# A change to a kernel

A Trainium2 kernel in raw Bass. Each change is traced through the code before it is run; then its result is given, and at the end why.

## The inputs

From the reference program:

~~~python
D_MODEL = 1024
BATCH = 1
SEQ = 256
DEPTH = 1
GRID_W = 64
CTX_LEN = 256
EPS = 1e-6
ROPE_THETA = 10000.0
Q_BLOCK = 128
DIFF_HEADS = 4
DIFF_HEAD_DIM = 64
DIFF_V_DIM = 2 * DIFF_HEAD_DIM
DIFF_WIDTH = DIFF_HEADS * DIFF_V_DIM
DIFF_SCALE = DIFF_HEAD_DIM ** -0.5
MLA_HEADS = 4
MLA_NOPE = 128
MLA_ROPE = 64
MLA_V = 128
MLA_Q_RANK = 256
MLA_KV_RANK = 128
MLA_WIDTH = MLA_HEADS * MLA_V
MLA_SCALE = (MLA_NOPE + MLA_ROPE) ** -0.5
MIX_WIDTH = DIFF_WIDTH + MLA_WIDTH
ROPE_PAIRS = DIFF_HEAD_DIM // 4
IN_SPLITS = (DIFF_HEADS * 2 * DIFF_HEAD_DIM,
             DIFF_HEADS * 2 * DIFF_HEAD_DIM,
             DIFF_HEADS * DIFF_V_DIM,
             MLA_Q_RANK,
             MLA_KV_RANK,
             MLA_ROPE)
IN_COLS = sum(IN_SPLITS)
N_EXPERTS = 32
TOP_K = 4
D_FF = 1024
SWIGLU_LIMIT = 7.0
SWIGLU_ALPHA = 1.702
MOE_BLOCK = 128
PLE_DIM = 256
MIX_WIDTH_2 = D_MODEL
POOL_WIDTH = MIX_WIDTH_2 // 2
POOL_WINDOWS = (2, 4, 8, 16)
N_POOL_GROUPS = len(POOL_WINDOWS)
def setup_inputs(seed=0):
    out = dict(first_inputs(seed))
    for name, value in second_inputs(seed + 1).items():
        if name != "x":
            out[name + "_2"] = value
    return out
def setup_inputs(seed=0):
    import zlib
    import numpy as np
    out = dict(_drawn_inputs(seed))
    spreads = {}
    factors = {'attn_norm_w': 3.856,
     'q_norm_w': 8.0,
     'kv_norm_w': 8.0,
     'lambda_q1': 4.064,
     'lambda_q2': 64.0,
     'lambda_k2': 3.886,
     'subln_w': 12.773,
     'router_b': 26.702,
     'b1': 28.535,
     'b2': 35.641,
     'attn_sinks_2': 5.295,
     'ln1_b_2': 2.892,
     'ln2_b_2': 3.158,
     'b_ple_gate_2': 8.0,
     'ffn_norm_w': 4.26}
    for name, (base, spread) in spreads.items():
        noise = np.random.default_rng([zlib.crc32(name.encode()), seed]).standard_normal(out[name].shape)
        drawn = base * np.exp(spread * noise) if base else spread * noise
        out[name] = __import__('jax').numpy.asarray(drawn.astype(out[name].dtype))
    for name, factor in factors.items():
        out[name] = (out[name] * factor).astype(out[name].dtype)
    return out
~~~

## The kernel

This version passes the check below. Parts that the changes do not touch are left out, as marked.

~~~python
from contextlib import ExitStack
import concourse.bass as bass
from concourse import mybir
F32 = mybir.dt.float32
F32R = mybir.dt.float32r
I32 = mybir.dt.int32
U32 = mybir.dt.uint32
ALU = mybir.AluOpType
ACT = mybir.ActivationFunctionType
AX = mybir.AxisListType.X
P = 128
D = 1024
KD = D // P
T = 256
NT = T // P
# ... lines 16 to 24 left out
E = 32
# ... lines 26 to 35 left out
QH, KVH, HD = 8, 2, 64
SLOPES = [2.0 ** (-8.0 * (h + 1) / QH) for h in range(QH)]
SLOTS = 12
SLOT = 2048
# ... lines 40 to 119 left out
for _what, _u in skewed_order(len(UNITS)):
    if _what == "score":
        FRONT_TILES += [f"s{_u}_{c}" for c in range(2 if UNITS[_u][0] == "d" else 1)]
    elif _what != "mix":
        FRONT_TILES.append(f"{'pT' if _what == 'turn' else 'av'}{_u}")
    if _what == "value" and _u == 3:
        FRONT_TILES += ["ada1", "ada2"] + [f"bc{n}" for n in range(8)]
# ... lines 127 to 133 stand in the diff
BACK_TILES += ["in0_0", "in1_0", "kT", "qT0", "qT1"]
SECOND_TILES = []
for _what, _u in second_order(len(UNITS2)):
# ... lines 137 to 143 left out
def place_tiles():
    held, at = [0] * 8, {}
    def put(name, bank):
        at[name] = (bank, held[bank])
        held[bank] += 1
    for part in (FRONT_TILES, BACK_TILES):
        for n, name in enumerate(part):
# ... lines 151 to 153 left out
    for n, name in enumerate(SECOND_TILES):
# ... lines 155 to 157 left out
    for n, name in enumerate([f"wide{t}_{c}" for t in range(NT) for c in range(2)]):
# ... lines 159 to 168 left out
def build(nc, a, out):
    with ExitStack() as ctx:
# ... lines 171 to 181 left out
        def sem(name):
            if name not in sems:
                sems[name] = ctx.enter_context(nc.semaphore(name))
                count[name] = 0
            return sems[name]
        banks = [ctx.enter_context(nc.psum_tensor(f"bank{i}", [P, 512], F32)) for i in range(8)]
        ring = sb("ring", [P, SLOTS, SLOT])
        ident = sb("ident", [P, P])
        ones = sb("ones", [P, P])
        xc = sb("xc", [P, 4, D])
        xn = sb("xn", [P, 4, D])
# ... lines 193 to 205 left out
        sq = sb("sq", [P, D])
# ... lines 207 to 213 left out
        dkT = xc[:, 0:2, :].rearrange("p a (h k) -> p (a h) k", h=2)
        dqT = sb("dqT", [P, H, T])
# ... lines 216 to 225 left out
        psum_sum = sb("psum_sum", [P, len(UNITS), 8])
        o = dk[:].rearrange("p (t a) c -> p t (a c)", t=NT)
        mixT = hT[:, 0:4, :].rearrange("p k (a t) -> p (k a) t", a=2)
# ... lines 229 to 235 stand in the diff
        rb = sb("rb", [1, E])
        logit = sb("logit", [P, NT, E])
        top = sb("top", [P, NT, 8])
# ... lines 239 to 268 left out
        final_w, ln1g, ln1b, gf = (bc[:, n, :] for n in range(4))
        ln2g, ln2b = xc[:, 0, :], xc[:, 1, :]
        bands = hT[:, 4:8, :].rearrange("p g (k t) -> p g k t", k=NT)
        w_pool = cq[:].rearrange("p t (g c) -> p (t g) c", g=2)
        p_tok = ckv[:].rearrange("p (t a) c -> p t (a c)", t=NT)
        neg_dist = kr[:, 0:2, :, :].rearrange("p t a c -> p (t a c)")
        sinks = kr[:, 2, 0, 0:QH]
        b_gate = dv[:, 0:2, :].rearrange("p t c -> p (t c)")
        x2 = xc[:, 2:4, :]
# ... lines 278 to 282 left out
        k2T = sq[:, 0:KVH * T].rearrange("p (h t) -> p h t", h=KVH)
# ... lines 284 to 326 left out
        def full(name):
            return sem(f"bank_full{tile_at[name][0]}")
# ... lines 329 to 332 left out
        def bank(name):
            return banks[tile_at[name][0]]
        def claim(pe, name):
            if use(name):
                pe.wait_ge(drained(name), use(name))
            return bank(name)
        def take(eng, name):
            eng.wait_ge(full(name), use(name) + 1)
            return bank(name)
        def wait_read(eng, name):
            eng.wait_ge(drained(name), use(name) + 1)
        def stepper(eng, link):
            def step(ins, name=None, tile=None, wait=True):
                if tile is not None:
                    s, v = drained(tile), use(tile) + 1
                else:
                    s = sem(name or link)
                    count[name or link] += 1
                    v = count[name or link]
                ins.then_inc(s, 1)
                if wait:
                    eng.wait_ge(s, v)
# ... lines 355 to 396 left out
        def round_weights(act, n):
# ... lines 398 to 401 left out
            act.activation(hi_of(n).bitcast(F32R), slot(chunk)[:, cols], ACT.Copy).then_inc(sem("w_rounded"), 1)
# ... lines 403 to 435 left out
        def load_chunk(sp, chunk):
            src, cols, parts = source(*chunk)
            dst = slot(chunk)[:, cols]
            if parts:
                dst = dst.rearrange("p (k n) -> p k n", k=parts)
# ... lines 441 to 445 left out
            sp.dma_start(dst, src).then_inc(sem(f"landed{SLOT_OF[chunk]}"), 16)
# ... lines 447 to 463 left out
        def load_most(eng):
            wait_read(eng, "rank")
            return eng.value_load(most_i[0:1, 0:1], min_val=0, max_val=T)
        def pair_loads(sp, n, pair, which):
            for i, (kind, k, second) in enumerate(PAIR_BLOCKS):
                expert = pair * 2 + second
                if kind == "w1":
                    src = a["w1"][0, expert, k * 2 * P:(k + 1) * 2 * P, :].rearrange("(p r) n -> p (r n)", p=P)
                else:
                    src = a["w2"][0, expert, k * 4 * P:(k + 1) * 4 * P, :].rearrange("(p r) n -> p (r n)", p=P)
# ... lines 474 to 492 left out
        def gather(pe, n, which, y_read):
# ... lines 494 to 496 left out
            for k in range(KD):
                if y_read is None and k % 4 == 0:
                    pe.wait_ge(sem("hf_done"), 3 + k // 4)
# ... lines 500 to 580 left out
        def act_rest(act, n, which):
# ... lines 582 to 587 left out
            act.activation(selgT, banks[SHARE_BANK][:, 0:T], ACT.Copy).then_inc(moe("share_read", which), 1)
# ... lines 589 to 594 left out
        def dve_pair(dve, n, pair, which):
# ... lines 596 to 610 left out
            for half in range(2):
# ... lines 612 to 614 left out
                dve.scalar_tensor_tensor(out=us[:, cols], in0=us[:, cols], scalar=1.0, in1=gs[:, cols],
                                         op0=ALU.add, op1=ALU.mult).then_inc(moe("up_gate", which), 1)
# ... lines 617 to 628 left out
            for q in range(4):
# ... lines 630 to 632 left out
                dve.tensor_tensor(x2[:, t, cols], x2[:, t, cols], banks[MIX_BANKS[c]][:], ALU.add)\
# ... lines 634 to 636 left out
        def _(sp):
            sp.dma_start(xc[:, 0:2, :], a["ctx"][0].rearrange("(t p) d -> p t d", p=P)).then_inc(sem("ctx_in"), 16)
            sp.dma_start(xc[:, 2:4, :], a["x"][0].rearrange("(t p) d -> p t d", p=P)).then_inc(sem("x_in"), 16)
# ... lines 640 to 646 left out
            for n, (t, lo, hi) in enumerate(GATES):
# ... lines 648 to 651 left out
        def _(pool):
            step = stepper(pool, "pool_link")
            step(pool.memset(ident[:], 0.0))
            step(pool.affine_select(out=ident[:], in_=ident[:], compare_op=ALU.not_equal, fill=1.0, base=0,
                                    pattern=[[-1, P]], channel_multiplier=1), "consts")
            step(pool.memset(ones[:], 1.0), "consts")
            step(pool.memset(cT[:], 0.0), "consts")
            step(pool.memset(mrows[:], 0.0), "consts")
            step(pool.tensor_scalar(not_first, ident[:, 0:1], -1.0, 1.0, ALU.mult, ALU.add), "consts")
            def load_biases(t):
                for i in range(2):
                    src = a["b_ada"][0, t * SLOT:(t + 1) * SLOT].rearrange("(q n) -> q n", q=4)
                    pool.dma_start(mrows[i:97 + i:32, t, :], src).then_inc(sem("bada_in" if t else "bada0_in"), 16)
            load_biases(0)
            pool.dma_start(rb[:], a["router_b"]).then_inc(sem("router_in"), 16)
            wait_read(pool, "modT")
            for n, name in enumerate(("lambda_q1", "lambda_k1", "lambda_q2", "lambda_k2")):
                pool.dma_start(lamv[:, n, :], a[name].broadcast_to([P, 64])).then_inc(sem("lam_in"), 16)
# ... lines 670 to 676 left out
            pool.dma_start(rw, a["router_w"][0].rearrange("(k p) e -> p k e", p=P)).then_inc(sem("router_in"), 16)
# ... lines 678 to 680 left out
            step(pool.iota(iota_i, pattern=[[1, CAP]], base=0, channel_multiplier=0), "iota_done")
            for at in (0, E):
                step(pool.iota(ahead_i[at:at + E, :], pattern=[[-1, 2], [0, CAP]], base=0, channel_multiplier=1), "iota_done")
# ... lines 684 to 704 stand in the diff
            for h in range(QH):
                step(pool.tensor_scalar(slopes[:, h, :].bitcast(F32R), ident[:], SLOPES[h], None, ALU.mult), "consts")
            pool.wait_ge(sem("mix_in"), 80)
            for blk in range(NT):
                w = (blk + 1) * P
                of = slice(1, w) if blk else slice(1, P + 1)
                ends = masks[blk][:, 0:1] if blk else masks[blk][:, 0:P + 2:P + 1]
                step(pool.tensor_scalar(ends.bitcast(F32R), ident[:, 0:1] if blk else ident[:, 0:2], 0.0, None, ALU.mult),
                     "consts")
                step(pool.tensor_scalar(masks[blk][:, of].bitcast(F32R), neg_dist[:, 1:w] if blk else neg_dist[:, P:2 * P],
                                        1.0, None, ALU.mult), "consts")
            step(pool.tensor_scalar(ones_r[:].bitcast(F32R), ones[:], 1.0, None, ALU.mult), "consts")
            step(pool.tensor_scalar(sink_hi[:].bitcast(F32R), sinks, 1.0, None, ALU.mult), "consts")
            step(pool.tensor_tensor(sink_parts[:, 1, :], sinks, sink_hi[:], ALU.subtract), "consts")
            for i, part in enumerate((sink_hi[:], sink_parts[:, 1, :])):
                step(pool.tensor_tensor(sink_parts[:, i, :], part, ident[:, i:i + 1].broadcast_to([P, QH]), ALU.mult), "consts")
            step(pool.tensor_tensor(sink_rows[:, :, 0].bitcast(F32R), sink_parts[:, 0, :], sink_parts[:, 1, :], ALU.add), "consts")
            step(pool.tensor_scalar(sink_rows[:, :, 1].bitcast(F32R), sinks, 0.0, None, ALU.mult), "consts")
            for n in SPLIT_BY_POOL[:AHEAD]:
                rest_of_weights(pool, n)
            pool.wait_ge(sem("moe_used"), 1)
            pool.dma_start(ln2g, a["ln2_g_2"].broadcast_to([P, D])).then_inc(sem("norm2_in"), 16)
            pool.dma_start(ln2b, a["ln2_b_2"].broadcast_to([P, D])).then_inc(sem("norm2_in"), 16)
            pool.dma_start(b_gate, a["b_ple_gate_2"].broadcast_to([P, D])).then_inc(sem("b_gate_in"), 16)
            for n in SPLIT_BY_POOL[AHEAD:]:
                rest_of_weights(pool, n)
        @block.scalar
        def _(act):
            step = stepper(act, "act_link")
            def load(dst, src, name, inc=16):
                act.dma_start(dst, src).then_inc(sem(name), 16)
# ... lines 736 to 745 left out
            for t in range(4):
                if t == 2:
                    act.wait_ge(sem("x_in"), 16)
                step(act.activation(sq[:], xc[:, t, :], ACT.Square, accum_out=stat[:, t:t + 1]), "ss_done")
            act.wait_ge(sem("ms_done"), 1)
            step(act.activation(stat[:, 8:12], stat[:, 4:8], ACT.Sqrt), "root_done")
            for k in range(KD):
                b = take(act, f"hT{k}")
                step(act.activation(hT[:, k, :], b[:], ACT.Copy), tile=f"hT{k}")
            for k in range(SPLIT_FROM, KD):
# ... lines 756 to 758 left out
                step(act.activation(in_hi(k, 0, IN_COLS).bitcast(F32R), slot(("w_in", k))[:, 0:IN_COLS], ACT.Copy),
# ... lines 760 to 763 left out
                step(act.activation(tok_hi[:, k, :].bitcast(F32R), hT[:, k, :], ACT.Copy), "in_rounded", wait=False)
            for k in range(SPLIT_FROM):
                for lo, hi in HALVES if k == 0 else [(0, IN_COLS)]:
                    step(act.activation(in_hi(k, lo, hi).bitcast(F32R), slot(("w_in", k))[:, lo:hi], ACT.Copy), "in_rounded",
                         wait=False)
                step(act.activation(tok_hi[:, k, :].bitcast(F32R), hT[:, k, :], ACT.Copy), "in_rounded", wait=False)
            act.wait_ge(sem("lam_sums"), 1)
            step(act.activation(lam[:, 2:4], lam[:, 0:2], ACT.Exp), "lam_exp")
            for t in range(4):
                if t == 2:
                    act.wait_ge(sem("ms_done"), 2)
                    step(act.activation(stat[:, 24:30], stat[:, 18:24], ACT.Sqrt), "root_done")
                if t < 2:
                    step(act.activation(dk[:, t, :], take(act, f"proj{t}_1")[:], ACT.Copy), tile=f"proj{t}_1")
                step(act.activation(dv[:, t, :], take(act, f"proj{t}_2")[:], ACT.Copy), tile=f"proj{t}_2")
            for h in range(H):
                b = take(act, f"dkT{h}")
                step(act.activation(dkT[:, h, :], b[:], ACT.Copy), tile=f"dkT{h}")
            for j in range(2):
                b = take(act, f"dqT{j}")
                step(act.activation(dqT[:, 2 * j:2 * j + 2, :], b[:].rearrange("p (h t) -> p h t", h=2),
                                    ACT.Copy, scale=DIFF_SCALE), tile=f"dqT{j}")
            for j in range(2):
                b = take(act, f"qnope{j}")
                if j == 0:
                    act.wait_ge(full("proj3_2"), use("proj3_2") + 1)
                    load(bc[:, 2, :], a["ffn_norm_w"].broadcast_to([P, D]), "ffnw_in")
                step(act.activation(qnT[:, 2 * j:2 * j + 2, :], b[:].rearrange("p (h t) -> p h t", h=2),
                                    ACT.Copy, scale=MLA_SCALE), tile=f"qnope{j}")
            act.wait_ge(full("proj3_2"), use("proj3_2") + 1)
            for h in range(H):
                b = take(act, f"knope{h}")
                step(act.activation(knT[:, h, :], b[:], ACT.Copy), tile=f"knope{h}")
            for what, u in skewed_order(len(UNITS)):
# ... lines 798 to 806 left out
                elif what == "turn":
# ... lines 808 to 810 left out
                    step(act.activation(probT[:, u % 2, :], b[:], ACT.Copy), tile=f"pT{u}")
                elif what == "value" and u == 5:
                    b = take(act, "columns")
                    step(act.activation(columns[:], b[:, 0:2 * KD].rearrange("p (n k) -> p n k", n=2), ACT.Copy), tile="columns")
                elif what == "value" and u == 9:
                    act.wait_ge(sem("ms_done"), 3)
                    step(act.activation(stat[:, 48:56], stat[:, 40:48], ACT.Sqrt), "root_done")
            for j in (2, 3):
                b = take(act, f"mixT{j}")
                step(act.activation(mixT[:, 2 * j:2 * j + 2, :], b[:].rearrange("p (k t) -> p k t", k=2), ACT.Copy),
                     tile=f"mixT{j}")
            act.wait_ge(sem("x1_done"), 2)
            step(act.activation(xn[:, 0, :], xc[:, 2, :], ACT.Square, accum_out=stat[:, 0:1]), "ss2_done")
            act.wait_ge(sem("ms_done"), 4)
            step(act.activation(stat[:, 4:5], stat[:, 2:3], ACT.Sqrt), "root_done")
            def residual_turned(t, j):
                b = take(act, f"x1T{t}_{j}")
                step(act.activation(x1T[:, 4 * j:4 * j + 4, t * P:(t + 1) * P], b[:].rearrange("p (k t) -> p k t", k=4),
# ... lines 829 to 836 stand in the diff
                                    accum_out=stat[:, 8 + n:9 + n]), "ss2_done")
                residual_turned(1, n)
            act.wait_ge(sem("ms_done"), 5)
# ... lines 840 to 846 left out
            for rows, raw in ((b1rows, b1raw), (b2rows, b2raw)):
                step(act.activation(rows[:].bitcast(F32R), raw, ACT.Copy), "bias_rounded", wait=False)
# ... lines 849 to 871 left out
                act.wait_ge(sem("ms_done"), 6 + t)
                step(act.activation(stat[:, 4 + t:5 + t], stat[:, 2 + t:3 + t], ACT.Sqrt), "root_done")
            def transposed(name, dst, k, scale=1.0):
                b = take(act, name)
                step(act.activation(dst, b[:].rearrange("p (k t) -> p k t", k=k), ACT.Copy, scale=scale), tile=name)
            def rounded(name, dst, k=2):
                b = take(act, name)
                step(act.activation(dst.bitcast(F32R), b[:].rearrange("p (k t) -> p k t", k=k), ACT.Copy), "tile_rounded",
# ... lines 880 to 924 left out
                act.wait_ge(sem("ms_done"), 8 + t)
# ... lines 926 to 947 left out
                act.wait_ge(sem("ms_done"), 10 + t)
# ... lines 949 to 958 left out
        def _(dve):
# ... lines 960 to 967 left out
            step(V.tensor_scalar(stat[:, 4:8], stat[:, 0:4], 1.0 / D, EPS, ALU.mult, ALU.add), "ms_done")
# ... lines 969 to 1060 left out
            step(V.tensor_scalar(stat[:, 22:24], stat[:, 16:18], 1.0 / Q_RANK, EPS, ALU.mult, ALU.add), "ms_done")
# ... lines 1062 to 1087 left out
            for what, u in skewed_order(len(UNITS)):
# ... lines 1089 to 1119 left out
                    step(V.tensor_scalar(stat[:, 40:48], stat[:, 32:40], 1.0 / P, EPS, ALU.mult, ALU.add), "ms_done")
# ... lines 1121 to 1128 left out
                if what == "value" and u == 3:
# ... lines 1130 to 1133 left out
                    for n in range(8):
                        b = take(dve, f"bc{n}")
                        dst = bc[:, n // 2, (n % 2) * 512:(n % 2) * 512 + 512]
# ... lines 1137 to 1158 left out
            for t in range(NT):
# ... lines 1160 to 1163 left out
                    step(V.tensor_tensor(xc[:, 2 + t, cols], xc[:, 2 + t, cols], sq[:, 0:512], ALU.add), "x1_done")
# ... lines 1165 to 1169 left out
                step(V.tensor_scalar(stat[:, 2 + t:3 + t], stat[:, t:t + 1], 1.0 / D, EPS, ALU.mult, ALU.add), "ms_done")
# ... lines 1171 to 1174 left out
                if t == 0:
                    for n in range(2):
# ... lines 1177 to 1179 left out
                        step(V.tensor_tensor(by_twos(hf[:, 0, cols], True), by_twos(sq[:, 0:512]), by_twos(bc[:, 1, cols]),
                                             ALU.add), "hf_done")
# ... lines 1182 to 1186 left out
                    wait_read(dve, "router_shift")
                choose(t)
            def second_rows(half):
                for n in (2 * half, 2 * half + 1):
                    cols = slice(n * 256, n * 256 + 256)
                    step(V.scalar_tensor_tensor(out=hf[:, 1, cols].rearrange("p (r s) -> p r s", r=2),
                                                in0=x1_scaled[:, cols].rearrange("p (s r) -> p r s", r=2), scalar=stat[:, 7:8],
                                                in1=bc[:, 1, cols].rearrange("p (s r) -> p r s", r=2),
                                                op0=ALU.mult, op1=ALU.add), "hf_done" if n % 2 else None)
            second_rows(0)
            b = take(dve, "rank")
            step(V.scalar_tensor_tensor(out=slots[:, :, 0:E], in0=b[:, 0:NT * E].rearrange("p (t e) -> p t e", t=NT),
                                        scalar=1.0, in1=chosen[:], op0=ALU.add, op1=ALU.mult))
            step(V.tensor_scalar(slots[:, :, 0:E], slots[:, :, 0:E], -1.0, None, ALU.add))
# ... lines 1201 to 1203 left out
            step(V.tensor_copy(most_i[:], most[:, 0:1]), tile="rank")
            dve.wait_ge(sem("topx_done"), NT)
            step(V.reciprocal(topx[:, :, 2:3], topx[:, :, 1:2]))
            step(V.tensor_tensor(gate4[:], topx[:, :, 4:8], topx[:, :, 2:3].broadcast_to([P, NT, TOP_K]), ALU.mult))
            step(V.tensor_tensor(hot, hot, gate4[:].unsqueeze(3).broadcast_to([P, NT, TOP_K, E]), ALU.mult))
            step(V.tensor_reduce(gates[:, :, 0:E], hot.rearrange("p t k e -> p t e k"), AX, ALU.add))
# ... lines 1210 to 1214 left out
            for n, (rows, raw) in enumerate(((b1rows, b1raw), (b2rows, b2raw))):
# ... lines 1216 to 1223 left out
            with dve.If(most_dve > CAP):
                with dve.Fori(1, ROUNDS) as r:
                    with dve.If(most_dve > r * CAP):
                        V.tensor_scalar(iota_s, iota_s, float(CAP), None, ALU.add).then_inc(moe("next_round", OVER), 1)
                        with dve.Fori(0, PAIRS) as pair:
                            n = (r - 1) * PAIRS + pair
                            dve.wait_ge(moe("next_round", OVER), r)
                            select(dve, n, pair, OVER)
                            dve_pair(dve, n, pair, OVER)
                V.memset(stat[:, 60:61], 0.0).then_inc(sem("over_done"), 1)
            dve.wait_ge(sem("norm_in"), 48)
            for t in range(NT):
                dve.wait_ge(sem("ss3_done"), t + 1)
                step(V.tensor_scalar(stat[:, 2 + t:3 + t], stat[:, t:t + 1], 1.0 / D, EPS, ALU.mult, ALU.add), "ms_done")
                dve.wait_ge(sem("root_done"), 6 + t)
                step(V.reciprocal(stat[:, 6 + t:7 + t], stat[:, 4 + t:5 + t]))
                for half in range(2):
                    cols = slice(half * 512, half * 512 + 512)
                    step(V.scalar_tensor_tensor(out=x2[:, t, cols], in0=x2[:, t, cols], scalar=stat[:, 6 + t:7 + t],
                                                in1=final_w[:, cols], op0=ALU.mult, op1=ALU.mult), "x2_done", wait=False)
            def rest_of(name, dst, hi, k=2):
# ... lines 1245 to 1247 left out
                step(V.tensor_tensor(dst.bitcast(F32R), b[:].rearrange("p (k t) -> p k t", k=k), hi, ALU.subtract),
# ... lines 1249 to 1264 left out
            for what, u in second_order(len(UNITS2)):
# ... lines 1266 to 1273 left out
                elif what == "turn":
# ... lines 1275 to 1278 left out
                elif what == "pool_out":
                    for j in range(2):
                        b = take(dve, f"py{j}")
                        for i in range(2):
                            g = 2 * j + i
                            src = b[:, i * T:(i + 1) * T]
                            step(V.tensor_scalar(x_hi[:, g, :].bitcast(F32R), src, vecT[:, 12 + g:13 + g], None, ALU.mult))
                            step(V.scalar_tensor_tensor(out=x_lo[:, g, :].bitcast(F32R), in0=src, scalar=vecT[:, 12 + g:13 + g],
                                                        in1=x_hi[:, g, :], op0=ALU.mult, op1=ALU.subtract),
                                 tile=f"py{j}" if i else None)
                elif what == "value":
# ... lines 1290 to 1293 left out
                    step(V.tensor_tensor(o2[:, blk, h * P:(h + 1) * P].rearrange("p (i c) -> p i c", i=2),
                                         b[:, 0:P].rearrange("p (i c) -> p i c", i=2),
                                         soft[:, u, 14:16].unsqueeze(2).broadcast_to([P, 2, HD]), ALU.mult),
# ... lines 1297 to 1299 left out
                elif what == "half":
# ... lines 1301 to 1303 left out
            def layer_norm(t, tiles, at, root, g, b_, done):
                for c in range(2):
                    cols = slice(c * 512, c * 512 + 512)
                    bk = take(dve, f"{tiles}{t}_{c}")
                    step(V.scalar_tensor_tensor(out=x2[:, t, cols], in0=x2[:, t, cols], scalar=DEEPNORM, in1=bk[:],
                                                op0=ALU.mult, op1=ALU.add), tile=f"{tiles}{t}_{c}")
                    step(V.bn_stats(bn[:, t, c, :], x2[:, t, cols]))
                step(V.bn_aggr(stat[:, 40 + 2 * t:42 + 2 * t], bn[:, t, :, :].rearrange("p c s -> p (c s)")))
                step(V.tensor_scalar(stat[:, at + t:at + t + 1], stat[:, 41 + 2 * t:42 + 2 * t], LN_EPS, None, ALU.add),
                     "ms_done")
                for c in range(2):
                    cols = slice(c * 512, c * 512 + 512)
                    step(V.scalar_tensor_tensor(out=x2[:, t, cols], in0=x2[:, t, cols], scalar=stat[:, 40 + 2 * t:41 + 2 * t],
                                                in1=g[:, cols], op0=ALU.subtract, op1=ALU.mult))
                    if c == 0:
                        dve.wait_ge(sem("root_done"), root + t)
                        step(V.reciprocal(stat[:, at + 8 + t:at + 9 + t], stat[:, at + 4 + t:at + 5 + t]))
                    step(V.scalar_tensor_tensor(out=x2[:, t, cols], in0=x2[:, t, cols], scalar=stat[:, at + 8 + t:at + 9 + t],
                                                in1=b_[:, cols], op0=ALU.mult, op1=ALU.add), done)
            layer_norm(0, "wo2", 12, 8, ln1g, ln1b, "h1_done")
            layer_norm(1, "wo2", 12, 8, ln1g, ln1b, "h1_done")
            for t in range(NT):
                for j in range(2):
                    of = (slice(None), slice(4 * j, 4 * j + 4), slice(t * P, (t + 1) * P))
                    rest_of(f"h1T{t}_{j}", h_lo[of], x_hi[of], 4)
            for n in (FIRST_FF + 1, FIRST_FF + 2):
# ... lines 1330 to 1346 left out
            for n in range(6):
                if n < 3:
                    t, c = divmod(n, 2)
                    b = take(dve, f"gate{t}_{c}")
                    step(V.tensor_tensor(gate_z[:, n, :], b[:], b_gate[:, c * 512:(c + 1) * 512], ALU.add), "gate_in",
                         wait=False)
                if n >= 1:
# ... lines 1354 to 1357 left out
                    step(V.tensor_tensor(x2[:, t, lo:hi], x2[:, t, lo:hi], z, ALU.add), "out_done")
        @block.tensor
        def _(pe):
            def mm(out_, lhsT, rhs, first, last):
                return pe.matmul(out_, lhsT, rhs, start=first, stop=last, skip_group_check=True)
            def mm3(out_, lhsT, rhs, first, last):
                (ah, al), (bh, bl) = lhsT, rhs
                mm(out_, ah, bh, first, False)
                mm(out_, ah, bl, False, False)
                return mm(out_, al, bh, False, last)
# ... lines 1368 to 1371 left out
            pe.transpose(b[:, 0:16], small[0:16, :], ident[0:16, 0:16]).then_inc(full("cT"), 1)
            def ada(t, ks=range(KD)):
                name = f"ada{t}"
                b = claim(pe, name) if ks[0] == 0 else bank(name)
# ... lines 1376 to 1397 left out
            pe.transpose(b[:, 0:16], small[32:48, :], ident[32:48, 32:48]).then_inc(full("vecT"), 1)
# ... lines 1399 to 1491 left out
            for h in range(H):
                b = claim(pe, f"knope{h}")
                mm(b[:], wkv[:, h, 0:NOPE], ckvT, True, True).then_inc(full(f"knope{h}"), 1)
# ... lines 1495 to 1506 left out
            for what, u in skewed_order(len(UNITS)):
# ... lines 1508 to 1532 left out
                elif what == "value":
# ... lines 1534 to 1536 left out
                    for n in range(4):
                        m = mm(b[:, 0:P], probT[:, u % 2, n * P:(n + 1) * P], vals[:, n, h * P:(h + 1) * P],
                               n == 0, n == 3)
                    m.then_inc(full(f"av{u}"), 1)
                if what == "value" and u == 3:
# ... lines 1542 to 1545 left out
                    for n, (third, q) in enumerate(((1, 0), (1, 1), (1, 2), (1, 3), (2, 0), (2, 1), (2, 2), (2, 3))):
                        b = claim(pe, f"bc{n}")
                        mm(b[:], ones[32 * q:32 * q + 1, :], mrows[32 * q:32 * q + 1, third, :], True, True)\
                            .then_inc(full(f"bc{n}"), 1)
                if what == "value" and u == 5:
                    wait_read(pe, "bc5")
                    b = claim(pe, "columns")
                    for n in range(2):
                        for k in range(KD):
                            m = pe.transpose(b[:, n * KD + k:n * KD + k + 1], bc[0:1, 1 + n, k * P:(k + 1) * P], ident[0:1, 0:1])
                    m.then_inc(full("columns"), 1)
            for j in range(4):
                if j == 0:
                    pe.wait_ge(sem("sub_done"), NT)
                elif j >= 2:
# ... lines 1561 to 1563 left out
                for kk in range(2):
                    for t in range(NT):
                        k = 2 * j + kk
                        m = pe.transpose(b[:, kk * T + t * P:kk * T + (t + 1) * P], o[:, t, k * P:(k + 1) * P], ident[:])
                m.then_inc(full(f"mixT{j}"), 1)
            def turn_residual(t, j):
                b = claim(pe, f"x1T{t}_{j}")
                for kk in range(4):
                    k = 4 * j + kk
                    m = pe.transpose(b[:, kk * P:(kk + 1) * P], xc[:, 2 + t, k * P:(k + 1) * P], ident[:])
                m.then_inc(full(f"x1T{t}_{j}"), 1)
            def router_product(b, t, ks):
                for k in ks:
                    if k % 4 == 0:
                        wait_read(pe, f"x1T{t}_{k // 4}")
                    m = mm(b[:, 0:E], x1T[:, k, t * P:(t + 1) * P], rw_scaled[:, k, :], k == 0, k == KD - 1)
                return m
            bw = {(t, n): claim(pe, f"wo{t}_{n}") for t in range(NT) for n in range(2)}
            for t in range(NT):
                for j in range(4):
                    n_ = ("w_out", j)
                    if t == 0:
                        ring_wait(pe, n_)
                        wait_read(pe, f"mixT{j}")
                    elif j == 1:
# ... lines 1589 to 1601 stand in the diff
                            k = 2 * j + kk
                            m = mm(bw[t, n][:], mixT[:, k, t * P:(t + 1) * P], w[:, kk, n * 512:(n + 1) * 512],
                                   k == 0, k == KD - 1)
                        if j == 3:
                            m.then_inc(full(f"wo{t}_{n}"), 1)
                        elif t == 1 and n == 1:
                            m.then_inc(freed, 1)
            def keep_running(n):
                for _ in range(n):
                    mm(bank("x1T0_1")[:, T:2 * T], ident[:], xc[:, 2, 0:T], True, True)
            pe.wait_ge(sem("x1_done"), 3)
            turn_residual(1, 0)
            pe.wait_ge(full("wo1_1"), use("wo1_1") + 1)
            pe.sem_inc(freed, 1)
            keep_running(2)
            pe.wait_ge(sem("x1_done"), 4)
            turn_residual(1, 1)
            b1 = claim(pe, "logits1")
            router_product(b1, 1, range(0, 4))
            pe.wait_ge(sem("below_done"), 1)
            b = claim(pe, "rank")
            pe.wait_ge(sem("chosen_done"), 1)
            mm(b[:, 0:E], below, chosen[:, 0, :], True, True)
            mm(b[:, E:2 * E], ones[:], chosen[:, 0, :], True, False)
            router_product(b1, 1, range(4, KD)).then_inc(full("logits1"), 1)
            keep_running(3)
            pe.wait_ge(sem("chosen_done"), 2)
            mm(b[:, E:2 * E], below, chosen[:, 1, :], False, True)
            mm(b[:, 2 * E:3 * E], ones[:], chosen[:, 0, :], True, False)
            mm(b[:, 2 * E:3 * E], ones[:], chosen[:, 1, :], False, True).then_inc(full("rank"), 1)
            keep_running(2)
            for name in ROUTER_TILES[:-1]:
                wait_read(pe, name)
            gather(pe, 0, MAIN, None)
            wait_read(pe, "rank")
# ... lines 1637 to 1654 left out
            def turn_one(name, src, ready, t):
                for j in range(2):
                    pe.wait_ge(sem(ready), NT * t + 1 + j)
                    b = claim(pe, f"{name}{t}_{j}")
                    for i in range(4):
                        k = 4 * j + i
                        m = pe.transpose(b[:, i * P:(i + 1) * P], src[:, t, k * P:(k + 1) * P], ident[:])
# ... lines 1662 to 1711 left out
            def turn_half(j):
# ... lines 1713 to 1715 left out
                for i in range(2):
                    for t in range(NT):
                        k = 2 * j + i
                        m = pe.transpose(b[:, i * T + t * P:i * T + (t + 1) * P], o2[:, t, k * P:(k + 1) * P], ident[:])
                m.then_inc(full(f"oT{j}"), 1)
            pe.wait_ge(sem("consts"), 5 + QH + 2 * NT + 7)
# ... lines 1722 to 1724 left out
            for what, u in second_order(len(UNITS2)):
                h, blk = UNITS2[u]
                w = 2 * P if blk else P + 1
                if what == "score":
                    b = [claim(pe, f"sw{u}_{i}") for i in range(2)]
                    for i in range(2):
                        mm(b[i][:, 0:masks[blk].shape[1]], slopes[:, 2 * h + i, :].bitcast(F32R), masks[blk][:].bitcast(F32R),
                           True, False)
                    for i in range(2):
                        mm(b[i][:, 0:2], ones_r[:].bitcast(F32R), sink_rows[:, 2 * h + i, :].bitcast(F32R), False, False)
                    for i in range(2):
                        rows = slice(HD * i, HD * i + HD)
                        mm(b[i][:, 1:w], q2T[rows, h, blk * P:(blk + 1) * P], k2T[rows, h // 2, blk:blk + w - 1], False, True)                            .then_inc(full(f"sw{u}_{i}"), 1)
                elif what == "turn":
# ... lines 1739 to 1741 left out
                    for i in range(2):
                        for n in range(blk + 1):
                            at = i * T + (n * P if blk else 1)
                            m = pe.transpose(b[:, (i * (blk + 1) + n) * P:(i * (blk + 1) + n + 1) * P],
                                             prob2[u % 4][:, at:at + P], ident[:])
                    m.then_inc(full(f"tw{u}"), 1)
                elif what == "value":
# ... lines 1749 to 1752 left out
                    for i in range(2):
                        for n in range(blk + 1):
                            at = (i * (blk + 1) + n) * P
                            v = v_behind[:, kv:kv + HD] if blk and n == 0 else v_tok[:, n, kv:kv + HD]
                            m = mm(b[:, i * HD:(i + 1) * HD], prob2T[u % 2][:, at:at + P], v, n == 0, n == blk)
                    m.then_inc(full(f"vw{u}"), 1)
                elif what == "pool":
                    wait_read(pe, "in0_0")
                    wait_read(pe, "in1_0")
                    pe.sem_inc(freed, 1)
                    pe.wait_ge(sem("mix_in"), 80)
                    for j in range(2):
                        b = claim(pe, f"pd{j}")
                        for i in range(2):
                            g = 2 * j + i
                            for t in range(NT):
                                m = mm(b[:, i * T:(i + 1) * T], u_tok[:, t, g * P:(g + 1) * P], bands[:, g, t, :],
                                       t == 0, t == 1)
                        m.then_inc(full(f"pd{j}"), 1)
                elif what == "pool_out":
                    for j in range(2):
                        wait_read(pe, f"pd{j}")
                        b = claim(pe, f"py{j}")
                        for i in range(2):
                            g = 2 * j + i
                            m = mm(b[:, i * T:(i + 1) * T], w_pool[:, g, :], pool_dT[:, g, :], True, True)
                        m.then_inc(full(f"py{j}"), 1)
                elif what == "half":
                    turn_half(0)
                elif what == "product":
# ... lines 1783 to 1785 left out
            def turn_p():
                b = claim(pe, "plT")
                for k in range(2):
                    for t in range(NT):
                        m = pe.transpose(b[:, k * T + t * P:k * T + (t + 1) * P], p_tok[:, t, k * P:(k + 1) * P], ident[:])
# ... lines 1791 to 1799 left out
            for t in range(NT):
                for n in range(2):
                    for j in (2, 3):
# ... lines 1803 to 1806 left out
                        elif t == 1 and n == 1:
# ... lines 1808 to 1883 left out
def shape_tables():
# ... lines 1885 to 1893 left out
    neg_dist = np.where((dist >= 0) & (dist < P), -dist, -1e32).astype(np.float32)
    pool_bands = np.zeros((4, T, T), np.float32)
# ... lines 1896 to 1920 left out
~~~

## The check

Each version is built for the chip and then run in the instruction-level simulator with its race detector on. The run must end, and the outputs must be finite and agree with the reference within bounds. A version can fail by a data race, a semaphore race, a deadlock, NaN or inf, wrong values, a read of memory that it has not written, or a refusal by the build. The simulator fills memory that was never written with NaN and refuses most reads of bytes that still belong to an earlier tile.

## Change 1, to the kernel above

~~~diff
--- before.py
+++ after.py
@@ -127,7 +127,7 @@
     if _what == "value" and _u == 5:
         FRONT_TILES.append("columns")
 FRONT_TILES += [f"mixT{j}" for j in range(4)] + [f"wo{t}_{n}" for t in range(NT) for n in range(2)]
-ROUTER_TILES = ["x1T0_0", "x1T0_1", "router_shift", "logits0", "x1T1_0", "x1T1_1", "logits1", "rank"]
+ROUTER_TILES = ["x1T0_0", "x1T0_1", "router_row", "router_shift", "parts0", "logits0", "x1T1_0", "x1T1_1", "logits1", "rank"]
 FRONT_TILES += ROUTER_TILES
 UNITS2 = [(h, b) for h in range(QH // 2) for b in reversed(range(NT))]
 BACK_TILES = [f"xT{t}_{j}" for t in range(NT) for j in range(2)] + [f"in{t}_{n}" for t in range(NT) for n in (1, 2)]
@@ -229,7 +229,8 @@
         bc = sb("bc", [P, 4, D])
         hf = xn[:, 2:4, :]
         x1T = hT[:, 4:8, :].rearrange("p k (a t) -> p (k a) t", a=2)
-        rw, rw_shift, rw_scaled = (xc[:, 1, n * KD * E:(n + 1) * KD * E].rearrange("p (k e) -> p k e", k=KD) for n in range(3))
+        rw, rw_scaled = (xc[:, 1, n * KD * E:(n + 1) * KD * E].rearrange("p (k e) -> p k e", k=KD) for n in range(2))
+        logit_parts, folder, shift_row = xc[:, 1, 512:512 + P], xc[:, 1, 640:640 + E], xc[0:1, 1, 672:672 + E]
         columns = sb("columns", [P, 2, KD])
         router_shift = sb("router_shift", [P, E])
         x1_scaled = xn[:, 1, :]
@@ -684,21 +685,24 @@
             step(pool.iota(evens_i, pattern=[[2, PAIRS]], base=0, channel_multiplier=0), "iota_done")
             wait_read(pool, "columns")
             pool.wait_ge(sem("router_in"), 32)
-            for n, dst in enumerate((rw_shift, rw_scaled)):
-                step(pool.tensor_tensor(dst, rw, columns[:, n, :].unsqueeze(2).broadcast_to([P, KD, E]), ALU.mult),
-                     "router_scaled")
+            step(pool.tensor_tensor(rw_scaled, rw, columns[:, 1, :].unsqueeze(2).broadcast_to([P, KD, E]), ALU.mult),
+                 "router_scaled")
+            step(pool.tensor_tensor(folder, ident[:, 0:E], ident[:, E:2 * E], ALU.add))
+            for q in (2, 3):
+                step(pool.tensor_tensor(folder, folder, ident[:, q * E:(q + 1) * E], ALU.add), "router_scaled")
+            wait_read(pool, "mixT3")
+            pool.dma_start(w_pool, a["w_pool_2"][0].rearrange("g c d -> c g d")).then_inc(sem("mix_in"), 16)
+            pool.dma_start(p_tok, a["p_2"][0, 0].rearrange("(t p) c -> p t c", p=P)).then_inc(sem("mix_in"), 16)
+            pool.dma_start(neg_dist, a["neg_dist"]).then_inc(sem("mix_in"), 16)
+            pool.dma_start(sinks, a["attn_sinks_2"].broadcast_to([P, QH])).then_inc(sem("mix_in"), 16)
             wait_read(pool, "wo1_1")
             for at in (0, E):
                 pool.dma_start(b1raw[at:at + E, :], a["b1"][0]).then_inc(sem("bias_in"), 16)
                 pool.dma_start(b2raw[at:at + E, :], a["b2"][0]).then_inc(sem("bias_in"), 16)
-            pool.wait_ge(sem("hf_done"), 2 * NT)
+            pool.wait_ge(sem("x1_done"), 2 * NT)
             for dst, name in ((final_w, "final_norm_w"), (ln1g, "ln1_g_2"), (ln1b, "ln1_b_2")):
                 src = a[name] if name != "final_norm_w" else a[name].rearrange("(a n) -> a n", a=1)
                 pool.dma_start(dst, src.broadcast_to([P, D])).then_inc(sem("norm_in"), 16)
-            pool.dma_start(w_pool, a["w_pool_2"][0].rearrange("g c d -> c g d")).then_inc(sem("mix_in"), 16)
-            pool.dma_start(p_tok, a["p_2"][0, 0].rearrange("(t p) c -> p t c", p=P)).then_inc(sem("mix_in"), 16)
-            pool.dma_start(neg_dist, a["neg_dist"]).then_inc(sem("mix_in"), 16)
-            pool.dma_start(sinks, a["attn_sinks_2"].broadcast_to([P, QH])).then_inc(sem("mix_in"), 16)
             wait_read(pool, "logits1")
             pool.dma_start(bands, a["pool_bands"].rearrange("g (k p) t -> p g k t", p=P)).then_inc(sem("mix_in"), 16)
             pool.wait_ge(sem("bias_split"), 2)
@@ -829,8 +833,12 @@
                                     ACT.Copy), tile=f"x1T{t}_{j}")
             for j in range(2):
                 residual_turned(0, j)
+            b = take(act, "router_row")
+            step(act.activation(shift_row, b[0:1, 0:E], ACT.Copy), tile="router_row")
             b = take(act, "router_shift")
             step(act.activation(router_shift[:], b[:, 0:E], ACT.Copy), tile="router_shift")
+            b = take(act, "parts0")
+            step(act.activation(logit_parts, b[:, 0:P], ACT.Copy), tile="parts0")
             for n in range(2):
                 act.wait_ge(sem("x1_done"), 3 + n)
                 step(act.activation(xn[:, 0, 0:512], xc[:, 3, n * 512:n * 512 + 512], ACT.Square,
@@ -1589,13 +1597,25 @@
                         pe.wait_ge(sem("x1_done"), 2)
                         for h in range(2):
                             turn_residual(0, h)
+                        pe.wait_ge(sem("router_scaled"), 3)
+                        b = claim(pe, "router_row")
+                        for k in range(KD):
+                            mm(b[0:1, 0:E], columns[:, 0, k:k + 1], rw[:, k, :], k == 0, False)
+                        mm(b[0:1, 0:E], ones[0:1, 0:1], rb[:], False, True).then_inc(full("router_row"), 1)
                     elif j == 2:
-                        pe.wait_ge(sem("router_scaled"), 2)
-                        b = claim(pe, "router_shift")
+                        wait_read(pe, "router_row")
+                        mm(claim(pe, "router_shift")[:, 0:E], ones[0:1, :], shift_row, True, True)\
+                            .then_inc(full("router_shift"), 1)
+                        for h in range(2):
+                            wait_read(pe, f"x1T0_{h}")
+                        b = claim(pe, "parts0")
                         for k in range(KD):
-                            mm(b[:, 0:E], ones[:], rw_shift[:, k, :], k == 0, False)
-                        mm(b[:, 0:E], ones[0:1, :], rb[:], False, True).then_inc(full("router_shift"), 1)
-                        router_product(claim(pe, "logits0"), 0, range(KD)).then_inc(full("logits0"), 1)
+                            q = k % 4
+                            m = mm(b[q * E:(q + 1) * E, 0:P], rw_scaled[:, k, :], x1T[:, k, 0:P], k < 4, k >= 4)
+                        m.then_inc(full("parts0"), 1)
+                    elif j == 3:
+                        wait_read(pe, "parts0")
+                        mm(claim(pe, "logits0")[:, 0:E], logit_parts, folder, True, True).then_inc(full("logits0"), 1)
                     w = slot(n_).rearrange("p (k n) -> p k n", k=2)
                     for n in range(2):
                         for kk in range(2):
~~~

### Trace

1. The hunks, in the diff's order.
   - `ROUTER_TILES` gains `router_row` and `parts0` (8 to 10 PSUM tiles), so bank and use numbers shift.
   - `xc[:, 1]` is recut: `rw` 0:256, `rw_scaled` 256:512, `logit_parts` 512:640, `folder` 640:672, `shift_row` 672:704 on partition 0.
   - Pool: one scaling multiply instead of two, three adds that build `folder`, and `router_scaled` ending at 3. Four `mix_in` DMAs move up behind `wait_read(pool, "mixT3")`. The wait before the `norm_in` DMAs changes from `hf_done` 4 to `x1_done` 4.
   - ACT: two new evacuations, `router_row` to `shift_row` and `parts0` to `logit_parts`.
   - PE: the router work of token tile 0 is spread over j = 1, 2, 3 of t = 1.

2. Overlay in `xc[:, 1]`. The last column used is 704, and the earlier layout reached 768. `dkT` places head 2 in columns 0:512 and head 3 in 512:1024, so the earlier `rw_scaled` at 512:768 already covered the head 3 columns that the new pieces use. Pool writes `folder` after `wait_read(pool, "columns")` and `router_in` 32, the point where the earlier `rw_scaled` was written. The guard on `dkT`'s last read falls in the omitted lines around the `rw` load. `ln2b` covers the same row, but its DMA follows `moe_used`, far past `logits0`. No new overlap shows.

3. `folder`. The first add gives `ident[:, 0:32] + ident[:, 32:64]`; q = 2 and q = 3 add columns 64:96 and 96:128. Entry (p, e) is 1 when p mod 32 = e. Each `step` waits on its own semaphore, so the in-place adds are ordered across the Q7 cores. `router_scaled` gets 1 from the multiply and 2 from the loop, which meets `pe.wait_ge(sem("router_scaled"), 3)`. Pool's wait on `router_in` 32 comes before these, so `rw` and `rb` have landed when PE passes.

4. `router_row`. For k = 0, 3 and 7 the operands are [128, 1] and [128, 32], with output [1, 32] and start only at k = 0. The bias product closes the group. ACT copies it to `shift_row`, and PE reads that after `wait_read(pe, "router_row")`. A one-row product with `ones[0:1, :]` then broadcasts it to 128 rows. The sum equals the old `rw_shift` product.

5. `parts0`. k = 0..3 start quadrants q = 0..3, and k = 4..7 accumulate there. Could the start at k = 1 clear the bits of q = 0? The Trainium skill's PSUM page says that a first matmul clears bits over the bank and only the 32-partition quadrants written, so the four groups are independent. Output starts 0, 32, 64 and 96 are valid column tiles on the TensorE page. `wait_read` on both `x1T0_h` precedes the reads of `x1T`. `logits0` contracts 128 (q, e) rows with `folder`, giving [128 tokens, 32].

6. Waiting order between ACT and PE. ACT takes x1T0_0, x1T0_1, `router_row`, `router_shift`, `parts0`; PE produces them in that order. PE's j = 3 wait needs only ACT's `parts0` copy, and ACT's next wait, `x1_done` 3, comes after that copy. There is no cycle.

7. Banks. The body of the placement loop is left out. If it deals tiles round robin over 8 banks, `rank` (index 9) would share the bank of `x1T0_1` (index 1). `keep_running` writes that bank with start between `mm(b[:, E:2 * E], ones[:], chosen[:, 0, :], True, False)` and its continuation. That would clear the bits, and a later call would meet DVE's read of `rank`. The printed lines do not settle it.

8. Moved `mix_in` DMAs. Destinations are `cq`, `ckv` and `kr`. The `mixT3` read follows the attention output `o`, hence the uses of `cq` and `ckvT` that feed it. The total is still five DMAs, 80, as the waits require. The exact last readers are partly omitted; nothing printed reads those buffers later under the old names.

9. The replaced wait. Pool now runs `pool.wait_ge(sem("x1_done"), 2 * NT)`, then DMAs into `final_w`, `ln1g`, `ln1b`. By `final_w, ln1g, ln1b, gf = (bc[:, n, :] for n in range(4))`, `ln1g` is `bc[:, 1, :]`. Who still reads `bc[:, 1]`? DVE does, in `by_twos(bc[:, 1, cols])` for t = 0 and in `second_rows`, with `in1=bc[:, 1, cols].rearrange(...)`.

10. Counts. `hf_done` gets 2 from t = 0, 1 from `second_rows(0)` at n = 1, and 1 more from the n = 3 piece; PE's `gather` waits for 3 and 4. The old wait for 4 therefore covered the last read of `bc[:, 1]`. `x1_done` reaches 4 in the residual add of t = 1, before that tile's `ms_done` step, `choose(1)` and `second_rows(0)`.

11. Could another line hold the DMA? Before it Pool has `wait_read(pool, "wo1_1")` and four bias DMAs, which it issues without waiting for completion. `wo1_1` is read for the same residual. The DMA of `ln1_g_2` is thus released while DVE still has the norm, the top-k work and the `second_rows` reads to do. No semaphore links these reads to the DMA. The write and the reads overlap in `bc[:, 1, 0:1024]`, and early landing would also put layer-norm gains in place of the shift.

12. Weighing. The router rework adds up, and the `rank` bank stays open. The unordered DMA write to `bc[:, 1]` against DVE's `second_rows` reads exists on every schedule. With the race detector on, the forecast is a data race there, ahead of the wrong values it could also produce.

Verdict before the run: it fails with a data race (chance of passing: 4 in 100).

### Result

The version failed with a data race.

~~~text
RaceCondition: Single-core race (core 0)
WRITE(bc) without proper synchronization with prior op READ(bc) which is DVE instruction #285, but this WRITE is only synchronized with DVE instructions through #281. The current op is SDMA packets on SWDGE queue 0 (qPoolDynamic) engines 0,1,2,3,4,5,6,7,8,9,10,11,12,13,14,15 (#24 on engine 0).
Prior Instruction I-2415 : DVE TensorTensor wait:S[ms_done]>=5 out=[dt.float32@xn_set+1536:[[4096, 128], [1, 512]]] in=[dt.float32@xc_set+3584:[[4096, 128], [1, 512]], dt.float32@bc_set+2560:[[4096, 128], [1, 512]]] op=AluOpType.mult  update:S[dve_link]++1
Current Instruction I-804 :  PL DMACopy out=[dt.float32@bc_set+2048:[[4096, 128], [1, 1024]]] in=[dt.float32@in_ln1_b_2_set:[[0, 128], [1, 1024]]] queue=qPoolDynamic mode=Copy oob_is_err=True cce_op=AluOpType.bypass single_packet=False ant_dge_precooked=False  update:S[norm_in]+=16
~~~

## Trying a fix

Steps 9 to 11 found the wait. The message shows `ln1b` (`bc+2048`) overwriting the shift-era `bc+2560` operand of I-2415, DVE #285, ordered only through #281. Restore `hf_done` 4. Step 7's likely `rank` clash, another effect of the change, needs `keep_running` on `router_row`'s bank.

~~~diff
--- before.py
+++ after.py
@@ -700,5 +700,5 @@
                 pool.dma_start(b1raw[at:at + E, :], a["b1"][0]).then_inc(sem("bias_in"), 16)
                 pool.dma_start(b2raw[at:at + E, :], a["b2"][0]).then_inc(sem("bias_in"), 16)
-            pool.wait_ge(sem("x1_done"), 2 * NT)
+            pool.wait_ge(sem("hf_done"), 2 * NT)
             for dst, name in ((final_w, "final_norm_w"), (ln1g, "ln1_g_2"), (ln1b, "ln1_b_2")):
                 src = a[name] if name != "final_norm_w" else a[name].rearrange("(a n) -> a n", a=1)
@@ -1629,5 +1629,5 @@
             def keep_running(n):
                 for _ in range(n):
-                    mm(bank("x1T0_1")[:, T:2 * T], ident[:], xc[:, 2, 0:T], True, True)
+                    mm(bank("router_row")[:, T:2 * T], ident[:], xc[:, 2, 0:T], True, True)
             pe.wait_ge(sem("x1_done"), 3)
             turn_residual(1, 0)
~~~

`hf_done` reaches 4 only after the last `second_rows` piece, which follows the reads of `bc[:, 2]` on DVE, so all three `norm_in` writes are ordered. PE already waits for the read of `router_row`, and under likely round-robin placement no later router tile uses its bank. The moved `mix_in` DMAs stay early. The main risks are a left-out reader of their buffers and a placement that is not round robin; a pass is still likelier. Chance of passing: 77 in 100.

The patched version passed the check.

The pass confirms that `hf_done` 4 orders the `bc` rewrites: a cure. It gives up the change's earlier release of the three `norm_in` DMAs. The `keep_running` hunk rests on a guessed placement and was not tested alone, so neither the `rank` clash nor its mending is proven. "shift-era" in the cause misleads: `bc[:, 2]` holds the row that the norm multiplies by, and `bc[:, 1]` the shift. The patched version was not run on a chip.

## Why change 1 failed

The deciding rule is that an overwrite must be ordered after the last read of everything it replaces. The message reports a read of `bc[:, 2]` that lacks this order. Before the change, `hf_done` 4 protected both rows: `second_rows` reads `x1_scaled` and `bc[:, 1]`, so its last increment follows the multiply that reads `bc[:, 2]` too. The Trainium skill's overview says that unsynchronised concurrent access is a real hazard, so a chip could read the layer-norm bias in place of the norm's multiplier (not run).

The trace in hindsight. The forecast was right, and steps 9 to 11 decided it.

Step 12 expects the race report at `bc[:, 1]`, but the reported pair is on `bc[:, 2]`, `ln1_b_2` against the `x1_scaled` multiply. The `bc[:, 1]` pair is equally unordered in the printed code, but the message does not name it. Steps 9 to 11 never checked `ln1b`.

Step 11's "`wo1_1` is read for the same residual" rests on left-out lines, as does step 7. Step 7's doubt is not settled by the result. Under round robin `rank` (index 9) meets `x1T0_1` (index 1); the patched version writes `bank("router_row")` (index 2) in `keep_running`, so it would lack that overlap.

To carry over. When a wait before DMAs into a reused buffer is replaced by an earlier one, list the last read, on each engine, of each row that the DMAs overwrite, and check that the new semaphore value or another wait orders the DMAs after every one.
